# A change to a kernel

A Trainium2 kernel in raw Bass. Each change is traced through the code before it is run; then its result is given, and at the end why.

## The inputs

From the reference program:

~~~python
D_MODEL = 1024
BATCH = 1
SEQ = 512
DEPTH = 2
MEM_LEN = 256
N_EVEN = (DEPTH + 1) // 2
N_ODD = DEPTH // 2
NORM_EPS = 1e-6
RW_HEAD_DIM = 64
RW_DIM = D_MODEL // 2
RW_HEADS = RW_DIM // RW_HEAD_DIM
RW_DECAY_RANK = 64
RW_A_RANK = 64
RW_GATE_RANK = 128
RW_GN_EPS = 64e-5
RW_PROJ = 3 * RW_DIM + RW_DECAY_RANK + RW_A_RANK + RW_GATE_RANK
SSD_HEAD_DIM = 64
SSD_DIM = D_MODEL // 2
SSD_HEADS = SSD_DIM // SSD_HEAD_DIM
SSD_GROUPS = 2
SSD_STATE = 128
SSD_CONV = 3
SSD_CHUNK = 128
SSD_CONV_DIM = SSD_DIM + 2 * SSD_GROUPS * SSD_STATE
SSD_PROJ = SSD_DIM + SSD_CONV_DIM + SSD_HEADS
AB_PROJ = RW_PROJ + SSD_PROJ
AB_OUT = RW_DIM + SSD_DIM
HG_HEADS = 8
HG_KEY_DIM = 128
HG_VAL_DIM = D_MODEL // HG_HEADS
HG_KEY_WIDTH = HG_HEADS * HG_KEY_DIM
HG_VAL_WIDTH = HG_HEADS * HG_VAL_DIM
HG_CHUNK = 64
HG_PROJ = 3 * HG_KEY_WIDTH + 2 * HG_VAL_WIDTH
XA_HEADS = 4
XA_HEAD_DIM = D_MODEL // XA_HEADS
FFN_DIM = ((8 * D_MODEL + 3 * 256 - 1) // (3 * 256)) * 256
~~~

The reference program's inputs, by name, type and shape:

~~~text
x: float32 [1, 512, 1024]
mem: float32 [1, 256, 1024]
mix_norm: float32 [2, 1024]
ab_w_in: float32 [1, 1024, 3336]
ab_w_out: float32 [1, 1024, 1024]
rw_mu: float32 [1, 1792]
rw_w0: float32 [1, 2, 512]
rw_w2: float32 [1, 2, 64, 512]
rw_a0: float32 [1, 512]
rw_a2: float32 [1, 64, 512]
rw_g2: float32 [1, 128, 512]
rw_k_k: float32 [1, 512]
rw_k_a: float32 [1, 512]
rw_r_k: float32 [1, 8, 64]
rw_gn_w: float32 [1, 512]
rw_gn_b: float32 [1, 512]
ssd_conv_w: float32 [1, 3, 1024]
ssd_conv_b: float32 [1, 1024]
ssd_dt_bias: float32 [1, 2, 8]
ssd_a_log: float32 [1, 2, 8]
ssd_d: float32 [1, 8]
ssd_norm_w: float32 [1, 512]
hg_w_in: float32 [1, 1024, 5120]
hg_w_out: float32 [1, 1024, 1024]
hg_norm_w: float32 [1, 1024]
hg_lb: float32 [2, 1024]
xa_norm: float32 [2, 1024]
mem_norm: float32 [2, 1024]
xa_wq: float32 [2, 1024, 1024]
xa_wkv: float32 [2, 1024, 2048]
xa_wo: float32 [2, 1024, 1024]
ffn_norm: float32 [2, 1024]
ffn_w_in: float32 [2, 1024, 5632]
ffn_w_out: float32 [2, 2816, 1024]
final_norm: float32 [1024]
~~~

## The kernel

This version passes the check below. Parts that the changes do not touch are left out, as marked.

~~~python
from contextlib import ExitStack
import numpy as np
import concourse.bass as bass
from concourse import mybir
F32 = mybir.dt.float32
F32R = mybir.dt.float32r
U32 = mybir.dt.uint32
ALU = mybir.AluOpType
ACT = mybir.ActivationFunctionType
AXX = mybir.AxisListType.X
P = 128
D, T, MEM = 1024, 512, 256
KD = D // P
NC = T // P
HD = 64
# ... lines 16 to 18 left out
XS0, B0, C0, Z0, REV0 = 14, 18, 20, 22, 26
HEADS = 8
# ... lines 21 to 28 left out
    at, n = {}, 0
# ... lines 30 to 33 left out
        at[name] = n
# ... lines 35 to 42 left out
        self.sem, self.names, self.next = sem, list(names[self.opened:]), 0
        self.value = {n: j + 1 for j, n in enumerate(self.names)}
        assert len(self.value) == len(self.names), "step names repeat"
    def one(self, name):
        assert self.names[self.next % len(self.names)] == name, (self.names[self.next % len(self.names)], name)
        self.next += 1
        return 1
    def at(self, name, i=0):
        return i * len(self.names) + (self.value[name] + self.opened)
    def passes(self, i):
        assert self.opened
        return i * len(self.names) + 1
class Ring:
    def __init__(self, slots, sems):
        self.slots, self.sems, self.base = slots, sems, [0, 0]
# ... lines 58 to 63 left out
    def at(self, u, n):
        return n * 16 + (self.base[u] + 16)
# ... lines 66 to 71 left out
def fori(engine, n0, n1):
    return engine.Fori(n0, n1)
def build_program(nc, dram, out_d, scratch_d):
    ctx = ExitStack()
    with ctx:
        def sb(name, words):
            return ctx.enter_context(nc.sbuf_tensor(name, [P, words], F32))[:, :]
        banks = [ctx.enter_context(nc.psum_tensor(f"bank{i}", [P, 512], F32))[:, :] for i in range(8)]
# ... lines 80 to 96 left out
        def table(name, width=P, at=0):
            return tab[:, TAB[name] + at:TAB[name] + at + width]
        ident, ones, blk = table("ident"), table("ones"), table("blk")
        def col(name, j=0, n=1):
            return cols[:, COL[name] + j:COL[name] + j + n]
        def chunk(ap, c):
            return ap[:, c * P:(c + 1) * P]
# ... lines 104 to 116 left out
        def hold(engine, name):
            engine.sem_inc(held[name], 1)
# ... lines 119 to 128 left out
        def steps(**named):
            sems = {n: nc.alloc_semaphore(name=n) for n in named}
            taken.extend(sems.values())
            return [Steps(sems[n], v) for n, v in named.items()]
        def area(scope, name, words):
            return scope.enter_context(nc.sbuf_tensor(name, [P, words], F32))[:, :]
# ... lines 135 to 139 left out
        class Projection:
# ... lines 141 to 154 left out
                def one(i, last):
                    for p in range(self.parts):
                        sp.wait_ge(self.lo_s.sem, self.lo_s.at(f"lo{p}", i))
                        if p + 2 < self.parts:
                            self.load(sp, i, p + 2)
                        elif not last:
                            self.load(sp, i + 1, p + 2 - self.parts)
                        elif p % 2 < self.extra:
                            ring.load(sp, self.w, self.passes * self.parts + p % 2, p % 2)
                        elif following is not None:
                            ring.load(sp, following, p % 2, p % 2)
# ... lines 166 to 179 left out
                def one(i, last, function):
                    for p in range(self.parts):
                        within = p + 2 < self.parts
                        if within or not last:
                            engine.wait_ge(self.pe_s.sem, self.pe_s.at(f"tile{p}", i))
                            if within:
                                split(engine, i, p + 2)
                            else:
                                split(engine, i + 1, p + 2 - self.parts)
                        if function and p % self.cuts == self.cuts - 1:
                            engine.wait_ge(self.pe_s.sem, self.pe_s.at(f"tile{p}", i))
                            function(i, p // self.cuts)
# ... lines 192 to 212 left out
            def products(self, pe, p, bank, ready=None):
                w, r, k0 = self.wt[p % 2], self.rhs, p % self.cuts * self.k
                first, last = p % self.cuts == 0, p % self.cuts == self.cuts - 1
# ... lines 216 to 229 left out
                def one(i, emptied):
                    for p in range(self.parts):
                        pe.wait_ge(self.lo_s.sem, self.lo_s.at(f"lo{p}", i))
                        if emptied and p % self.cuts == 0:
                            emptied(p // self.cuts, i - 1)
                        ready = self.ready if emptied is None and p == 0 else None
                        self.products(pe, p, p // self.cuts, ready).then_inc(self.pe_s.sem, self.pe_s.one(f"tile{p}"))
# ... lines 237 to 266 left out
        class NormSource:
            def __init__(self, scope, name, src, rhs, gain, width=T, room=None, squares=None, keep=None, kept=None):
                self.squares, self.kept = squares, kept
                self.src, self.rhs, self.gain, self.width = src, rhs, gain, width
                room = area(scope, name + "_norm", 5 * width) if room is None else room
# ... lines 272 to 372 left out
        def add_to_residual(scope, name, w, rhs, following, source=None, **shape):
# ... lines 374 to 379 left out
            def tile(i, u):
                return xT[:, bass.ds(i * (2 * T) + u * T, T)]
            with nc.Block() as block:
# ... lines 383 to 398 left out
                def _(dve):
                    dve.memset(x_squares, 0.0).then_inc(zero_s.sem, zero_s.one("zero"))
# ... lines 401 to 403 left out
                    dve.wait_ge(zero_s.sem, zero_s.at("zero"))
                    def add(i, u):
                        dve.tensor_tensor(tile(i, u), banks[u], tile(i, u), ALU.add).then_inc(v_s.sem, v_s.one(f"x{u}"))
                        dve.wait_ge(a_s.sem, a_s.at(f"square{u}", i))
                        dve.tensor_tensor(x_squares, square[u], x_squares, ALU.add).then_inc(v_s.sem, v_s.one(f"sum{u}"))
# ... lines 409 to 411 left out
        proj = area(mixer0, "proj0", REV0 * T + 8 * T)
        p3 = proj.rearrange("p (n t) -> p n t", t=T)
# ... lines 414 to 427 left out
        def rwkv_ssd_projection(outer):
            work = area(outer, "ab_work", 5160)
# ... lines 430 to 438 left out
            with ExitStack() as scope:
# ... lines 440 to 452 left out
                with nc.Block() as block:
# ... lines 454 to 473 left out
                    def _(act):
# ... lines 475 to 477 left out
                        def rwkv_tile(i, u):
                            act.wait_ge(v_s.sem, v_s.passes(i))
                            act.activation(raw[u][:, 1:513], banks[u], ACT.Copy).then_inc(act_s.sem, act_s.one(f"raw{u}"))
                        def conv_tile(i, u):
# ... lines 482 to 484 left out
                            act.activation(raw[u][:, 1:513], banks[u], ACT.Copy).then_inc(ac_s.sem, ac_s.one(f"raw{u}"))
# ... lines 486 to 488 left out
                        def z_tile(i, u):
                            act.activation(proj[:, bass.ds(i * (2 * T) + (Z0 + u - 2 * (nrw + nx)) * T, T)], banks[u],
# ... lines 491 to 493 left out
                        act.activation(pr.wt[0].hi_flat, slots[0][:, 0:pr.words], ACT.Copy).then_inc(dth_s.sem, dth_s.one("hi"))
                        act.activation(decay_rate, cols[0:8, COL["alog"]:COL["alog"] + 2], ACT.Exp).then_inc(dta_s.sem, dta_s.one("rate"))
                        act.wait_ge(dtv_s.sem, dtv_s.at("minus"))
                        act.activation(dt_m, dt_m, ACT.Exp).then_inc(dta_s.sem, dta_s.one("exp"))
# ... lines 498 to 500 left out
                    def _(dve):
                        dve.sem_inc(v_s.sem, 1)
                        dve.sem_inc(vc_s.sem, 1)
# ... lines 504 to 507 left out
                        for u in range(2):
                            dve.memset(raw[u][:, 0:1], 0.0).then_inc(set_s.sem, set_s.one(f"zero{2 * u}"))
                            dve.memset(raw[u][:, 513:514], 0.0).then_inc(set_s.sem, set_s.one(f"zero{2 * u + 1}"))
                        dve.tensor_scalar(mu_half, col("mu", 0, 14), 0.5, None, ALU.mult).then_inc(set_s.sem, set_s.one("half"))
                        dve.tensor_scalar(mu_rest, col("mu", 0, 14), -1.0, 1.0, ALU.mult, ALU.add).then_inc(set_s.sem, set_s.one("rest"))
                        dve.wait_ge(set_s.sem, set_s.at("rest"))
                        def rwkv_tile(i, u):
                            j = i * 2 + u
                            half = mu_half[:, bass.ds(j, 1)]
                            dve.wait_ge(act_s.sem, act_s.at(f"raw{u}", i))
                            dve.tensor_scalar(t1[u], raw[u][:, 1:513], mu_rest[:, bass.ds(j, 1)], None,
                                              ALU.mult).then_inc(v_s.sem, v_s.one(f"mid{u}"))
                            dve.wait_ge(v_s.sem, v_s.at(f"mid{u}", i))
                            dve.scalar_tensor_tensor(t2[u], raw[u][:, 0:512], half, t1[u],
                                                     ALU.mult, ALU.add).then_inc(v_s.sem, v_s.one(f"left{u}"))
                            dve.wait_ge(v_s.sem, v_s.at(f"left{u}", i))
                            dve.scalar_tensor_tensor(proj[:, bass.ds(i * (2 * T) + u * T, T)],
                                                     raw[u][:, 2:514], half, t2[u], ALU.mult, ALU.add).then_inc(v_s.sem, v_s.one(f"right{u}"))
                        def conv_tile(i, u):
                            def tap(n):
                                return cols[:, bass.ds(i * 8 + (COL["taps"] + 4 * u + n - 8 * nrw), 1)]
# ... lines 529 to 531 left out
                            dve.tensor_scalar(t1[u], raw[u][:, 1:513], tap(1), tap(3), ALU.mult, ALU.add).then_inc(vc_s.sem, vc_s.one(f"mid{u}"))
                            dve.wait_ge(vc_s.sem, vc_s.at(f"mid{u}", i0))
                            dve.scalar_tensor_tensor(t2[u], raw[u][:, 0:512], tap(0), t1[u],
                                                     ALU.mult, ALU.add).then_inc(vc_s.sem, vc_s.one(f"left{u}"))
                            dve.wait_ge(vc_s.sem, vc_s.at(f"left{u}", i0))
                            dve.scalar_tensor_tensor(conv[u], raw[u][:, 2:514], tap(2), t2[u],
                                                     ALU.mult, ALU.add).then_inc(vc_s.sem, vc_s.one(f"right{u}"))
                        pr.vector(dve, (nrw, rwkv_tile), (nx, conv_tile), (nz, None))
                        dve.wait_ge(dth_s.sem, dth_s.at("hi"))
                        dve.tensor_tensor(pr.wt[0].lo_flat, slots[0][:, 0:pr.words], as_f32(pr.wt[0].hi_flat),
                                          ALU.subtract).then_inc(dtl_s.sem, dtl_s.one("lo"))
                        dve.wait_ge(dtp_s.sem, dtp_s.at("dt"))
                        for d in range(2):
                            dve.tensor_scalar(dt_x[:, d * T:(d + 1) * T], banks[2][0:8, :],
                                                         cols[0:8, COL["dtb"] + d:COL["dtb"] + d + 1], None, ALU.add).then_inc(dtv_s.sem, dtv_s.one(f"x{d}"))
# ... lines 547 to 551 left out
                        for d in range(2):
                            dve.scalar_tensor_tensor(
                                dt[:, d * T:(d + 1) * T], dirs[d](dt_x[:, d * T:(d + 1) * T]), 0.0,
                                dirs[d](dt_m[:, d * T:(d + 1) * T]), ALU.max, ALU.add).then_inc(dtv_s.sem, dtv_s.one(f"dt{d}"))
                        dve.wait_ge(dtv_s.sem, dtv_s.at("dt1"))
                        for d in range(2):
                            dve.tensor_scalar(dt_x[:, d * T:(d + 1) * T], dt[:, d * T:(d + 1) * T],
                                                         decay_rate[:, d:d + 1], None, ALU.mult).then_inc(dtv_s.sem, dtv_s.one(f"la{d}"))
                        dve.wait_ge(dtv_s.sem, dtv_s.at("la1"))
                        dve.wait_ge(loads2, 16)
                        for d in range(2):
                            dve.tensor_tensor_scan(cum[:, d * T:(d + 1) * T], tab[0:8, TAB["reset"]:TAB["reset"] + T],
                                                              dt_x[:, d * T:(d + 1) * T], 0.0, ALU.mult, ALU.add).then_inc(dtv_s.sem, dtv_s.one(f"cum{d}"))
                    @block.gpsimd
                    def _(pool):
                        pool.sem_inc(g_s.sem, 1)
                        source.gpsimd(pool)
                        with fori(pool, 0, nx) as i:
                            for u in range(2):
                                pool.wait_ge(ac_s.sem, ac_s.at(f"silu{u}", i))
                                for name, at, src in (("fwd", XS0, sil[u]), ("rev", REV0, sil[u][:, ::-1])):
                                    pool.tensor_copy(proj[:, bass.ds(i * (2 * T) + (at + u) * T, T)], src).then_inc(g_s.sem, g_s.one(f"{name}{u}"))
                pr.end()
            return dt, cum
        stored_cum = ctx.enter_context(nc.semaphore("cum_stored"))
        with ExitStack() as inner:
            dt_sb, cum_sb = rwkv_ssd_projection(inner)
# ... lines 579 to 634 stand in the diff
                        for c in range(NC):
                            w = d * T + c * P
                            k = (d * NC + c) * 8
                            pe.transpose(banks[0][:, k:k + 8], dt_sb[:, w:w + P], ident[0:8, 0:8])
# ... lines 639 to 784 stand in the diff
            with ExitStack() as scope:
                v_s, a_s, pe_s = steps(
                    gate_vec=["both"] + [f"skip{j}" for j in range(4)] + ["gated", "inverse"] + [f"out{j}" for j in range(4)],
                    gate_act=["square", "root0", "root1"], gate_pe=["sum0", "sum1"])
                with nc.Block() as block:
                    @block.vector
                    def _(dve):
                        dve.tensor_tensor(both.rearrange("p (j t) -> p j t", t=T), h3[:, 0:4, :], h3[:, 4:8, ::-1],
                                                   ALU.add).then_inc(v_s.sem, v_s.one("both"))
                        dve.wait_ge(v_s.sem, v_s.at("both"))
                        for j in range(4):
                            dve.scalar_tensor_tensor(skip[:, j * T:(j + 1) * T], p3[:, XS0 + j, :], col("ssd_d", j),
                                                              both[:, j * T:(j + 1) * T], ALU.mult, ALU.add).then_inc(v_s.sem, v_s.one(f"skip{j}"))
                        dve.wait_ge(v_s.sem, v_s.at("skip3"))
                        dve.tensor_tensor(hT[:, 4 * T:8 * T], skip, proj[:, Z0 * T:(Z0 + 4) * T], ALU.mult).then_inc(v_s.sem, v_s.one("gated"))
                        dve.wait_ge(a_s.sem, a_s.at("root1"))
                        dve.reciprocal(inv, root).then_inc(v_s.sem, v_s.one("inverse"))
                        dve.wait_ge(v_s.sem, v_s.at("inverse"))
                        for j in range(4):
                            dve.scalar_tensor_tensor(h3[:, 4 + j, :], h3[:, 4 + j, :], col("ssd_w", j),
                                                              inv[:, (j // 2) * T:(j // 2 + 1) * T], ALU.mult, ALU.mult).then_inc(v_s.sem, v_s.one(f"out{j}"))
# ... lines 806 to 825 left out
        def rwkv(outer):
            spans = [[xT, 0, 8 * T], [proj, XS0 * T, REV0 * T + 8 * T], [dt_cum, 0, 4 * T],
                     [area(outer, "rw_work", RW_WORDS), 0, RW_WORDS]]
            def take(words):
                for s in spans:
                    if s[1] + words <= s[2]:
                        s[1] += words
                        return s[0][:, s[1] - words:s[1]]
                raise ValueError("no room")
            r_st, v_st, a_t, sg0, sg1, kk, km, b_t = (take(T) for _ in range(8))
            assert spans[0][1] == spans[0][2]
            sg, ka1 = [sg0, sg1], b_t
            low, sq, rk = take(T), take(T), take(T)
            cum, cen, cex, pos, neg, prv = (take(T) for _ in range(6))
            b_i, k_i, v_r = take(T), take(T), take(T)
            x_m = [take(T), take(T)]
            y_m = [take(T), take(T)]
            o_t, osq = take(T), take(T)
            def chunks_of_pairs():
                return take(2 * NC * P).rearrange("p (c w t) -> p c w t", c=NC, w=2)
# ... lines 846 to 848 left out
            x_t = [[take(T), take(T)] for d in range(2)]
            b_tok, k_tok, v_tok = ([take(T) for d in range(2)] for _ in range(3))
            state, added, rhs, sa = (take(P) for _ in range(4))
            vec, mid, carry = take(8), take(4), [take(4), take(4)]
            tanh_ad, gate_in = p3[:, 12, :], p3[:, 13, :]
            y_bank, z_bank, zt_bank = [4, 6], [3, 5], [7, 0]
            turn_bank = [3, 4, 5]
            score_bank = {("ac", 0, 0): 6, ("ac", 0, 1): 7, ("ac", 1, 0): 0, ("ac", 1, 1): 3,
# ... lines 857 to 859 left out
            hs = [slice(h * HD, (h + 1) * HD) for h in heads]
# ... lines 861 to 865 left out
            chain_end = 4 * NC
            def vcol(name):
                return vec[:, RW_VECS.index(name):RW_VECS.index(name) + 1]
            def tile_col(name, ct):
                return cols[:, bass.ds(ct * 8 + (COL["rw"] + RW_VECS.index(name)), 1)]
            def tile_of(ap, ct, first=0):
                return ap[:, bass.ds(ct * T + first * T, T)]
# ... lines 873 to 877 left out
            scores = [f"{m}{h}{q}_%d" for m in ("ac", "be") for h in heads for q in range(2)]
            masked = scores[:3] + ["xa0_%d", "xt0_%d"] + scores[3:5] + ["xa1_%d", "xt1_%d"] + scores[5:]
            with ExitStack() as scope:
                zero_s, pre_a = steps(rw_zero=[f"{m}{d}{h}" for d in range(2) for h in heads for m in ("ac", "be")] + ["y0", "y1"],
                                      rw_pre=["tanh", "gate"])
                i_pe, i_act, i_vec = steps(
                    rw_I_pe=both_dirs(["turn0_%d", "turn1_%d", "turn2_%d"] + scores + ["x0_%d", "x1_%d"]
# ... lines 885 to 901 left out
                f_pe, f_act, f_vec = steps(
                    rw_F_pe=["mean", "var"], rw_F_act=["^", "osq", "oroot"],
                    rw_F_vec=["^", "centre", "oinv", "on", "og", "ob", "res"])
                def wait_chain(engine, ct, d, before):
                    if d:
                        engine.wait_ge(c_pe.sem, c_pe.passes(ct))
                    elif before is not None:
                        engine.wait_ge(c_pe.sem, c_pe.at("o3_0", before))
# ... lines 910 to 936 left out
                with nc.Block() as block:
# ... lines 938 to 988 left out
                    def _(pe):
# ... lines 990 to 1014 left out
                        def slot_I(t, ct, d, before):
                            kind, *which = slot_list[t]
                            prev = ("_0", ct) if d else ("_1", before)
                            if kind == "turn":
                                n, = which
                                src = (b_i, k_i, v_r)[n]
# ... lines 1021 to 1028 left out
                            if kind == "score":
# ... lines 1030 to 1044 left out
                                bank = banks[score_bank[m, h, q]].rearrange("p (c w) -> p c w", c=2)
# ... lines 1046 to 1170 left out
                                act.wait_ge(zero_s.sem, zero_s.at("y1"))
# ... lines 1172 to 1276 left out
                                    dve.wait_ge(zero_s.sem, zero_s.at("y1"))
# ... lines 1278 to 1329 left out
                                dve.tensor_tensor(o_t, o_t, osq, ALU.mult).then_inc(f_vec.sem, f_vec.one("on"))
                            if t == 27:
                                dve.wait_ge(f_vec.sem, f_vec.at("on", ct))
# ... lines 1333 to 1347 left out
        def cross_attention(n, outer):
# ... lines 1349 to 1379 left out
            def in_turn(scores, rest):
                scores(0)
                for h in heads:
                    if h + 1 < len(heads):
                        scores(h + 1)
                    rest(h)
# ... lines 1386 to 1389 left out
            def turned(h):
                return prob_t[h % 2].rearrange("p (b t) -> p b t", b=2)
            with nc.Block() as block:
# ... lines 1393 to 1396 left out
                def _(pe):
                    def scores(h):
# ... lines 1399 to 1426 left out
                def _(dve):
                    def scores(h):
# ... lines 1429 to 1450 left out
                def _(act):
                    def scores(h):
# ... lines 1453 to 1488 left out
                        def tile(i, u):
                            if u == 0:
                                act.wait_ge(v_s.sem, v_s.passes(i))
                                act.activation(silu, banks[0], ACT.Silu).then_inc(a_s.sem, a_s.one("silu"))
                            else:
                                act.wait_ge(v_s.sem, v_s.at("gated", i))
                                act.activation(gated.hi_flat[:, bass.ds(i * T, T)], both, ACT.Copy).then_inc(a_s.sem, a_s.one("hi"))
# ... lines 1496 to 1501 left out
                        def tile(i, u):
                            if u:
                                dve.wait_ge(v_s.sem, v_s.passes(i))
                                dve.wait_ge(a_s.sem, a_s.at("silu", i))
                                dve.tensor_tensor(both, silu, banks[1], ALU.mult).then_inc(v_s.sem, v_s.one("gated"))
                                dve.wait_ge(a_s.sem, a_s.at("hi", i))
                                at = bass.ds(i * T, T)
                                dve.tensor_tensor(gated.lo_flat[:, at], both, as_f32(gated.hi_flat)[:, at],
                                                  ALU.subtract).then_inc(v_s.sem, v_s.one("lo"))
# ... lines 1511 to 1518 left out
        def hgrn_projection(outer):
# ... lines 1520 to 1523 left out
            room = area(outer, "hg_gates", 2 * T + 24)
            sig = [room[:, u * T:(u + 1) * T] for u in range(2)]
            low, rest, top = (room[:, 2 * T + 8 * j:2 * T + 8 * j + 8] for j in range(3))
            a_s, f_s, pre_v, pre_a = steps(hg_emptied=["a0", "a1"], hg_gate=["^", "f0", "f1"],
                                           hg_pre_vec=["top", "d0", "d1", "sum", "inv", "low", "rest"], hg_pre_act=["e0", "e1"])
            with nc.Block() as block:
# ... lines 1530 to 1544 left out
                        def tile(i, u):
                            act.activation(proj1[:, bass.ds(i * (2 * T) + u * T, T)], banks[u], func).then_inc(a_s.sem, a_s.one(f"a{u}"))
# ... lines 1547 to 1553 left out
                def _(dve):
# ... lines 1555 to 1571 left out
                    def gate(d):
                        def tile(i, u):
                            first = (HEADS // 2) * (1 + d)
                            dve.wait_ge(a_s.sem, a_s.at(f"a{u}", i))
                            c = bass.ds(i * 2 + (u - 2 * first), 1)
                            dve.tensor_scalar(proj1[:, bass.ds(i * (2 * T) + u * T, T)], dirs[d](sig[u]), rest[:, c], low[:, c],
                                              ALU.mult, ALU.add).then_inc(f_s.sem, f_s.one(f"f{u}"))
# ... lines 1579 to 1584 left out
        def hgrn(outer):
            nl = len(LEVELS)
            words = 15400
            work = area(outer, "hg_work", words)
            used = [0]
            def take(n):
                used[0] += n
                assert used[0] <= words
                return work[:, used[0] - n:used[0]]
# ... lines 1594 to 1601 left out
            v_bank, k_bank, add_bank, o_bank, norm_bank = 4, 5, 6, [7, 4], [5, 6]
# ... lines 1603 to 1640 left out
            with nc.Block() as block:
# ... lines 1642 to 1716 left out
                                act.activation(ks[p][d], tot[p][d], ACT.Identity, scale=-1.0, bias=col("one")).then_inc(p_act.sem, p_act.one(f"ks_{d}"))
                    run(act, level, tail, prep)
                @block.tensor
                def _(pe):
# ... lines 1721 to 1745 left out
                    def tail(t, h, p):
                        turns = {1: ("v", 0), 2: ("k", 0), 3: ("v", 1), 4: ("k", 1)}
                        if t in turns:
                            m, d = turns[t]
                            src, bank = (i_d[d], v_bank) if m == "v" else (ks[p][d], k_bank)
# ... lines 1751 to 1856 left out
        def final_norm(outer):
            name, src, width, gain = "norm_final", x3, T, "final"
            dst = area(outer, "normed", KD * T).rearrange("p (n t) -> p n t", t=T)
# ... lines 1860 to 1916 left out
def kernel(**inputs):
# ... lines 1918 to 1925 left out
    zero = np.zeros((64, 512), f)
# ... lines 1927 to 1980 left out
    scratch_d = nc.dram_tensor("scratch_cum", (2 * 8 * T,), F32, kind="Internal").ap()
# ... lines 1982 to 1985 left out
~~~

## The check

Each version is built for the chip and then run in the instruction-level simulator with its race detector on. The run must end, and the outputs must be finite and agree with the reference within bounds. A version can fail by a data race, a semaphore race, a deadlock, NaN or inf, wrong values, a read of memory that it has not written, or a refusal by the build. The simulator fills memory that was never written with NaN and refuses most reads of bytes that still belong to an earlier tile.

## Change 1, to the kernel above

~~~diff
--- before.py
+++ after.py
@@ -579,56 +579,52 @@
         hT = area(mixer0, "hT0", KD * T)
         h3 = hT.rearrange("p (n t) -> p n t", t=T)
         def ssd(outer):
-            work, room = area(outer, "ssd_work", 4656), area(outer, "ssd_room", 9 * T)
-            cumb = work[:, 0:2048]
-            xs_st, b_st, c_st = work[:, 2048:3072], work[:, 3072:3584], work[:, 3584:4096]
-            state = work[:, 4112:4368]
-            o = 4368
-            dt_tok, cum_tok, ecum = work[:, o:o + 64], work[:, o + 64:o + 128], work[:, o + 128:o + 192]
-            cum16, dt16, ecum16, eend, wdiff, wexp = (work[:, o + 192 + 16 * j:o + 208 + 16 * j] for j in range(6))
+            PASSES = [(d, g) for d in range(2) for g in range(2)]
+            UNITS = [(d, g, c) for d, g in PASSES for c in range(NC)]
+            room = area(outer, "ssd_room", 27 * T)
             used = [0]
             def take(n):
                 used[0] += n
                 return room[:, used[0] - n:used[0]]
+            cumb = [take(4 * T) for _ in PASSES]
+            state = take(256)
+            dt_tok, cum_tok, ecum = take(64), take(64), take(64)
+            eend, wexp = take(64), take(64)
             dec, mix = [take(T), take(T)], [take(T), take(T)]
             sm, btok = [take(P), take(P)], [take(P), take(P)]
             xdt, xdtw, y2 = [take(256), take(256)], [take(256), take(256)], [take(256), take(256)]
             y1, tmp = take(256), take(256)
             score_bank, turn_bank, y_bank, off_bank, add_bank, back_bank = [0, 1], [2, 7], 3, 4, 5, 6
+            def tile(first, d, n):
+                return p3[:, (REV0 - XS0) * d + first + n, :]
             def h4(ap):
                 return ap.rearrange("p (h w) -> p h w", h=4)
-            def per_head(ap16, c, w):
-                return ap16[:, 4 * c:4 * c + 4].unsqueeze(2).broadcast_to([P, 4, w])
-            pre_pe, pre_v, pre_a = steps(ssd_pre_pe=["tok"], ssd_pre_vec=["dt_tok", "cum_tok"], ssd_pre_act=["ecum"])
-            def each_chunk(names):
-                return [f"{n}{c}" for c in range(NC) for n in names]
-            s_act, s_vec, s_pool = steps(ssd_S_act=["xs", "b", "c", "eend", "wexp"], ssd_S_vec=["zero", "wdiff"],
-                                         ssd_S_pool=["cum16", "dt16", "ecum16"])
-            f_pe, f_act, f_vec, f_pool = steps(
-                ssd_F_pe=each_chunk(["scores", "turned"]), ssd_F_act=each_chunk(["dec", "btok"]),
-                ssd_F_vec=each_chunk(["cap", "sm", "xdt", "xdtw", "mix"]), ssd_F_pool=each_chunk(["dec"]))
-            b_pe, b_act, b_vec = steps(
-                ssd_B_pe=["^"] + each_chunk(["off", "add", "y", "back"]), ssd_B_act=["^"] + each_chunk(["out"]),
-                ssd_B_vec=["^"] + each_chunk(["y1", "hdecay", "hadd", "y2"]))
-            cumb_sem = ctx.enter_context(nc.semaphore("cumb_loaded"))
-            def each_pass(engine, stage, front, back):
-                with fori(engine, 0, 2) as d:
-                    with fori(engine, 0, 2) as g:
-                        it = d * 2 + g
-                        stage(d, g, it)
-                        front(0, it)
-                        for c in range(NC):
-                            if c + 1 < NC:
-                                front(c + 1, it)
-                            back(c, d, g, it)
+            def heads_of(ap, d, g, c):
+                return ap[:, (d * NC + c) * 8 + g * 4:(d * NC + c) * 8 + g * 4 + 4]
+            def per_head(ap, unit, w):
+                return heads_of(ap, *unit).unsqueeze(2).broadcast_to([P, 4, w])
+            def chunk_ends(it):
+                return cumb[it].rearrange("p (h c t) -> p c h t", h=4, t=P)[:, :, :, P - 1]
+            def heads_of_pass(ap, d, g):
+                return ap.rearrange("p (n h) -> p n h", h=8)[:, d * NC:(d + 1) * NC, g * 4:g * 4 + 4]
+            pre_pe, pre_v, pre_a = steps(ssd_pre_pe=["tok"], ssd_pre_vec=["dt_tok", "cum_tok", "state"] + [f"wdiff{i}" for i in range(4)],
+                                         ssd_pre_act=["ecum"] + [f"{n}{i}" for i in range(4) for n in ("eend", "wexp")])
+            f_pe, f_act, f_vec, f_pool = steps(ssd_F_pe=["scores", "turned"], ssd_F_act=["dec", "btok"],
+                                               ssd_F_vec=["cap", "sm", "xdt", "xdtw", "mix"], ssd_F_pool=["dec"])
+            off_pe, b_pe, b_act, b_vec = steps(ssd_off_pe=["off"], ssd_B_pe=["add", "y", "back"], ssd_B_act=["out"],
+                                       ssd_B_vec=["y1", "hdecay", "hadd", "y2"])
+            cumb_sem = [ctx.enter_context(nc.semaphore(f"cumb{i}_loaded")) for i in range(len(PASSES))]
+            def in_turn(front, back):
+                front(0)
+                for w in range(len(UNITS)):
+                    if w + 1 < len(UNITS):
+                        front(w + 1)
+                    back(w)
             with nc.Block() as block:
                 @block.sync
                 def _(sp):
-                    with fori(sp, 0, 2) as d:
-                        with fori(sp, 0, 2) as g:
-                            sp.wait_ge(b_vec.sem, b_vec.passes(d * 2 + g))
-                            sp.dma_start(cumb, scratch_d[bass.ds(d * (8 * T) + g * (4 * T), 4 * T)].partition_broadcast(P)
-                                         ).then_inc(cumb_sem, 16)
+                    for it in range(len(PASSES)):
+                        sp.dma_start(cumb[it], scratch_d[it * 4 * T:(it + 1) * 4 * T].partition_broadcast(P)).then_inc(cumb_sem[it], 16)
                 @block.tensor
                 def _(pe):
                     for d in range(2):
@@ -639,146 +635,127 @@
                             ins = pe.transpose(banks[1][:, k:k + 8], cum_sb[:, w:w + P], ident[0:8, 0:8])
                     ins.then_inc(pre_pe.sem, pre_pe.one("tok"))
                     pe.wait_ge(pre_v.sem, pre_v.at("cum_tok"))
-                    pe.sem_inc(b_pe.sem, 1)
-                    def stage(d, g, it):
-                        pe.wait_ge(b_vec.sem, b_vec.passes(it))
-                        pe.wait_ge(s_act.sem, s_act.at("c", it))
-                    def front(c, it):
-                        u = c % 2
-                        if c >= 2:
-                            pe.wait_ge(f_vec.sem, f_vec.at(f"sm{c - 2}", it))
-                        pe.matmul(banks[score_bank[u]][:, 0:P], chunk(b_st, c), chunk(c_st, c), start=True, stop=True
-                                  ).then_inc(f_pe.sem, f_pe.one(f"scores{c}"))
-                        if c >= 2:
-                            pe.wait_ge(f_vec.sem, f_vec.at(f"xdt{c - 2}", it))
-                            pe.wait_ge(f_act.sem, f_act.at(f"btok{c - 2}", it))
+                    def front(w):
+                        (d, g, c), u = UNITS[w], w % 2
+                        if w >= 2:
+                            pe.wait_ge(f_vec.sem, f_vec.at("sm", w - 2))
+                        pe.matmul(banks[score_bank[u]][:, 0:P], chunk(tile(B0, d, g), c), chunk(tile(C0, d, g), c), start=True, stop=True
+                                  ).then_inc(f_pe.sem, f_pe.one("scores"))
+                        if w >= 2:
+                            pe.wait_ge(f_act.sem, f_act.at("btok", w - 2))
                         bank = banks[turn_bank[u]]
                         for j in range(2):
-                            pe.transpose(chunk(bank, j), chunk(xs_st, NC * j + c), ident)
-                        pe.transpose(chunk(bank, 2), chunk(b_st, c), ident).then_inc(f_pe.sem, f_pe.one(f"turned{c}"))
-                    def back(c, d, g, it):
-                        u = c % 2
+                            pe.transpose(chunk(bank, j), chunk(tile(XS0, d, 2 * g + j), c), ident)
+                        pe.transpose(chunk(bank, 2), chunk(tile(B0, d, g), c), ident).then_inc(f_pe.sem, f_pe.one("turned"))
+                    def back(w):
+                        (d, g, c), u = UNITS[w], w % 2
+                        if w:
+                            pe.wait_ge(b_vec.sem, b_vec.at("hadd", w - 1))
                         if c:
-                            pe.wait_ge(b_vec.sem, b_vec.at(f"hadd{c - 1}", it))
-                        else:
-                            pe.wait_ge(s_vec.sem, s_vec.at("zero", it))
-                        pe.matmul(banks[off_bank][:, 0:256], chunk(c_st, c), state, start=True, stop=True).then_inc(b_pe.sem, b_pe.one(f"off{c}"))
-                        pe.wait_ge(f_vec.sem, f_vec.at(f"xdtw{c}", it))
-                        pe.wait_ge(f_act.sem, f_act.at(f"btok{c}", it))
-                        pe.matmul(banks[add_bank][:, 0:256], btok[u], xdtw[u], start=True, stop=True).then_inc(b_pe.sem, b_pe.one(f"add{c}"))
-                        pe.wait_ge(f_vec.sem, f_vec.at(f"mix{c}", it))
-                        if c:
-                            pe.wait_ge(b_vec.sem, b_vec.at(f"y2{c - 1}", it))
+                            pe.matmul(banks[off_bank][:, 0:256], chunk(tile(C0, d, g), c), state, start=True, stop=True
+                                      ).then_inc(off_pe.sem, off_pe.one("off"))
+                        pe.wait_ge(f_vec.sem, f_vec.at("xdtw", w))
+                        pe.wait_ge(f_act.sem, f_act.at("btok", w))
+                        pe.matmul(banks[add_bank][:, 0:256], btok[u], xdtw[u], start=True, stop=True).then_inc(b_pe.sem, b_pe.one("add"))
+                        pe.wait_ge(f_vec.sem, f_vec.at("mix", w))
+                        if w:
+                            pe.wait_ge(b_vec.sem, b_vec.at("y2", w - 1))
                         for h in range(4):
                             ins = pe.matmul(banks[y_bank][:, h * HD:(h + 1) * HD], chunk(mix[u], h),
                                             xdt[u][:, h * HD:(h + 1) * HD], start=True, stop=True)
-                        ins.then_inc(b_pe.sem, b_pe.one(f"y{c}"))
-                        pe.wait_ge(b_vec.sem, b_vec.at(f"y2{c}", it))
-                        if c:
-                            pe.wait_ge(b_act.sem, b_act.at(f"out{c - 1}", it))
-                        else:
-                            pe.wait_ge(b_act.sem, b_act.passes(it))
+                        ins.then_inc(b_pe.sem, b_pe.one("y"))
+                        pe.wait_ge(b_vec.sem, b_vec.at("y2", w))
+                        if w:
+                            pe.wait_ge(b_act.sem, b_act.at("out", w - 1))
                         for j in range(2):
                             ins = pe.transpose(chunk(banks[back_bank], j), chunk(y2[u], j), ident)
-                        ins.then_inc(b_pe.sem, b_pe.one(f"back{c}"))
-                    each_pass(pe, stage, front, back)
+                        ins.then_inc(b_pe.sem, b_pe.one("back"))
+                    in_turn(front, back)
                 @block.scalar
                 def _(act):
-                    act.sem_inc(b_act.sem, 1)
                     act.wait_ge(pre_v.sem, pre_v.at("cum_tok"))
                     act.activation(ecum, cum_tok, ACT.Exp).then_inc(pre_a.sem, pre_a.one("ecum"))
-                    def stage(d, g, it):
-                        act.wait_ge(b_pe.sem, b_pe.passes(it))
-                        act.wait_ge(b_vec.sem, b_vec.passes(it))
-                        base = d * (12 * T)
-                        act.activation(xs_st, proj[:, bass.ds(base + g * (2 * T) + XS0 * T, 2 * T)], ACT.Copy).then_inc(s_act.sem, s_act.one("xs"))
-                        act.activation(b_st, proj[:, bass.ds(base + g * T + B0 * T, T)], ACT.Copy).then_inc(s_act.sem, s_act.one("b"))
-                        act.activation(c_st, proj[:, bass.ds(base + g * T + C0 * T, T)], ACT.Copy).then_inc(s_act.sem, s_act.one("c"))
-                        act.wait_ge(cumb_sem, it * 16 + 16)
-                        ends = cumb.rearrange("p (h c t) -> p c h t", h=4, t=P)[:, :, :, P - 1]
-                        act.activation(eend.rearrange("p (c h) -> p c h", h=4), ends, ACT.Exp).then_inc(s_act.sem, s_act.one("eend"))
-                        act.wait_ge(s_vec.sem, s_vec.at("wdiff", it))
-                        act.activation(wexp, wdiff, ACT.Exp).then_inc(s_act.sem, s_act.one("wexp"))
-                    def front(c, it):
-                        u = c % 2
-                        act.wait_ge(f_vec.sem, f_vec.at(f"cap{c}", it))
-                        act.activation(dec[u], dec[u], ACT.Exp).then_inc(f_act.sem, f_act.one(f"dec{c}"))
-                        act.wait_ge(f_vec.sem, f_vec.at(f"xdt{c}", it))
-                        if c >= 2:
-                            act.wait_ge(b_pe.sem, b_pe.at(f"add{c - 2}", it))
-                        act.activation(btok[u], chunk(banks[turn_bank[u]], 2), ACT.Copy).then_inc(f_act.sem, f_act.one(f"btok{c}"))
-                    def back(c, d, g, it):
-                        act.wait_ge(b_pe.sem, b_pe.at(f"back{c}", it))
-                        act.activation(h3[:, bass.ds(d * 4 + g * 2, 2), c * P:(c + 1) * P],
+                    for it, (d, g) in enumerate(PASSES):
+                        act.wait_ge(cumb_sem[it], 16)
+                        act.activation(heads_of_pass(eend, d, g), chunk_ends(it), ACT.Exp).then_inc(pre_a.sem, pre_a.one(f"eend{it}"))
+                        act.wait_ge(pre_v.sem, pre_v.at(f"wdiff{it}"))
+                        act.activation(heads_of_pass(wexp, d, g), heads_of_pass(wexp, d, g), ACT.Exp).then_inc(pre_a.sem, pre_a.one(f"wexp{it}"))
+                    def front(w):
+                        u = w % 2
+                        act.wait_ge(f_vec.sem, f_vec.at("cap", w))
+                        act.activation(dec[u], dec[u], ACT.Exp).then_inc(f_act.sem, f_act.one("dec"))
+                        act.wait_ge(f_vec.sem, f_vec.at("xdt", w))
+                        if w >= 2:
+                            act.wait_ge(b_pe.sem, b_pe.at("add", w - 2))
+                        act.activation(btok[u], chunk(banks[turn_bank[u]], 2), ACT.Copy).then_inc(f_act.sem, f_act.one("btok"))
+                    def back(w):
+                        d, g, c = UNITS[w]
+                        act.wait_ge(b_pe.sem, b_pe.at("back", w))
+                        act.activation(h3[:, d * 4 + g * 2:d * 4 + g * 2 + 2, c * P:(c + 1) * P],
                                        banks[back_bank][:, 0:256].rearrange("p (j t) -> p j t", t=P),
-                                       ACT.Copy).then_inc(b_act.sem, b_act.one(f"out{c}"))
-                    each_pass(act, stage, front, back)
+                                       ACT.Copy).then_inc(b_act.sem, b_act.one("out"))
+                    in_turn(front, back)
                 @block.gpsimd
                 def _(pool):
-                    def stage(d, g, it):
-                        pool.wait_ge(b_vec.sem, b_vec.passes(it))
-                        pool.wait_ge(pre_a.sem, pre_a.at("ecum"))
-                        hold(pool, "pool")
-                        for name, dst, src in (("cum16", cum16, cum_tok), ("dt16", dt16, dt_tok), ("ecum16", ecum16, ecum)):
-                            pool.tensor_copy(dst.rearrange("p (c h) -> p c h", h=4),
-                                             src.rearrange("p (n h) -> p n h", h=8)[:, bass.ds(d * 4, 4), bass.ds(g * 4, 4)]
-                                             ).then_inc(s_pool.sem, s_pool.one(name))
-                        pool.wait_ge(cumb_sem, it * 16 + 16)
-                        pool.wait_ge(s_pool.sem, s_pool.at("cum16", it))
-                    def front(c, it):
-                        if c >= 2:
-                            pool.wait_ge(f_vec.sem, f_vec.at(f"mix{c - 2}", it))
-                        pool.tensor_tensor(h4(dec[c % 2]), h4(cumb)[:, :, c * P:(c + 1) * P], per_head(cum16, c, P),
-                                           ALU.subtract).then_inc(f_pool.sem, f_pool.one(f"dec{c}"))
-                    def back(c, d, g, it):
-                        pass
-                    each_pass(pool, stage, front, back)
+                    pool.wait_ge(pre_v.sem, pre_v.at("cum_tok"))
+                    for w, (d, g, c) in enumerate(UNITS):
+                        it = w // NC
+                        if c == 0:
+                            pool.wait_ge(cumb_sem[it], 16)
+                        if w >= 2:
+                            pool.wait_ge(f_vec.sem, f_vec.at("mix", w - 2))
+                        pool.tensor_tensor(h4(dec[w % 2]), h4(cumb[it])[:, :, c * P:(c + 1) * P], per_head(cum_tok, (d, g, c), P),
+                                           ALU.subtract).then_inc(f_pool.sem, f_pool.one("dec"))
                 @block.vector
                 def _(dve):
-                    dve.sem_inc(b_vec.sem, 1)
                     dve.wait_ge(pre_pe.sem, pre_pe.at("tok"))
                     dve.tensor_copy(dt_tok, banks[0][:, 0:64]).then_inc(pre_v.sem, pre_v.one("dt_tok"))
                     dve.tensor_copy(cum_tok, banks[1][:, 0:64]).then_inc(pre_v.sem, pre_v.one("cum_tok"))
-                    def stage(d, g, it):
-                        dve.wait_ge(b_pe.sem, b_pe.passes(it))
-                        dve.memset(state, 0.0).then_inc(s_vec.sem, s_vec.one("zero"))
-                        dve.wait_ge(s_pool.sem, s_pool.at("ecum16", it))
-                        dve.wait_ge(cumb_sem, it * 16 + 16)
-                        ends = cumb.rearrange("p (h c t) -> p c h t", h=4, t=P)[:, :, :, P - 1]
-                        dve.tensor_tensor(wdiff.rearrange("p (c h) -> p c h", h=4), ends,
-                                          cum16.rearrange("p (c h) -> p c h", h=4), ALU.subtract).then_inc(s_vec.sem, s_vec.one("wdiff"))
-                    def front(c, it):
-                        u = c % 2
-                        dve.wait_ge(f_pool.sem, f_pool.at(f"dec{c}", it))
-                        dve.tensor_scalar(dec[u], dec[u], 0.0, None, ALU.min).then_inc(f_vec.sem, f_vec.one(f"cap{c}"))
-                        dve.wait_ge(f_pe.sem, f_pe.at(f"scores{c}", it))
-                        if c >= 2:
-                            dve.wait_ge(f_vec.sem, f_vec.at(f"mix{c - 2}", it))
-                        dve.tensor_tensor(sm[u], banks[score_bank[u]][:, 0:P], table("incl"), ALU.mult).then_inc(f_vec.sem, f_vec.one(f"sm{c}"))
-                        dve.wait_ge(f_pe.sem, f_pe.at(f"turned{c}", it))
-                        if c >= 2:
-                            dve.wait_ge(b_pe.sem, b_pe.at(f"y{c - 2}", it))
-                        dve.tensor_tensor(h4(xdt[u]), h4(banks[turn_bank[u]][:, 0:256]), per_head(dt16, c, HD), ALU.mult).then_inc(f_vec.sem, f_vec.one(f"xdt{c}"))
-                        dve.wait_ge(s_act.sem, s_act.at("wexp", it))
-                        dve.wait_ge(f_vec.sem, f_vec.at(f"xdt{c}", it))
-                        dve.tensor_tensor(h4(xdtw[u]), h4(xdt[u]), per_head(wexp, c, HD), ALU.mult).then_inc(f_vec.sem, f_vec.one(f"xdtw{c}"))
-                        dve.wait_ge(f_act.sem, f_act.at(f"dec{c}", it))
-                        dve.tensor_tensor(h4(mix[u]), h4(dec[u]), sm[u].unsqueeze(1).broadcast_to([P, 4, P]), ALU.mult).then_inc(f_vec.sem, f_vec.one(f"mix{c}"))
-                    def back(c, d, g, it):
-                        u = c % 2
-                        dve.wait_ge(b_pe.sem, b_pe.at(f"off{c}", it))
-                        if c:
-                            dve.wait_ge(b_vec.sem, b_vec.at(f"y2{c - 1}", it))
-                        dve.tensor_tensor(h4(y1), h4(banks[off_bank][:, 0:256]), per_head(ecum16, c, HD), ALU.mult).then_inc(b_vec.sem, b_vec.one(f"y1{c}"))
-                        dve.tensor_tensor(h4(tmp), h4(state), per_head(eend, c, HD), ALU.mult).then_inc(b_vec.sem, b_vec.one(f"hdecay{c}"))
-                        dve.wait_ge(b_pe.sem, b_pe.at(f"add{c}", it))
-                        dve.wait_ge(b_vec.sem, b_vec.at(f"hdecay{c}", it))
-                        dve.tensor_tensor(state, banks[add_bank][:, 0:256], tmp, ALU.add).then_inc(b_vec.sem, b_vec.one(f"hadd{c}"))
-                        dve.wait_ge(b_pe.sem, b_pe.at(f"y{c}", it))
-                        if c >= 2:
-                            dve.wait_ge(b_pe.sem, b_pe.at(f"back{c - 2}", it))
-                        dve.tensor_tensor(y2[u], banks[y_bank][:, 0:256], y1, ALU.add).then_inc(b_vec.sem, b_vec.one(f"y2{c}"))
-                    each_pass(dve, stage, front, back)
+                    dve.memset(state, 0.0).then_inc(pre_v.sem, pre_v.one("state"))
+                    dve.wait_ge(pre_v.sem, pre_v.at("state"))
+                    for it, (d, g) in enumerate(PASSES):
+                        dve.wait_ge(cumb_sem[it], 16)
+                        dve.tensor_tensor(heads_of_pass(wexp, d, g), chunk_ends(it), heads_of_pass(cum_tok, d, g),
+                                          ALU.subtract).then_inc(pre_v.sem, pre_v.one(f"wdiff{it}"))
+                    def front(w):
+                        unit, u = UNITS[w], w % 2
+                        dve.wait_ge(f_pool.sem, f_pool.at("dec", w))
+                        dve.tensor_scalar(dec[u], dec[u], 0.0, None, ALU.min).then_inc(f_vec.sem, f_vec.one("cap"))
+                        dve.wait_ge(f_pe.sem, f_pe.at("scores", w))
+                        if w >= 2:
+                            dve.wait_ge(f_vec.sem, f_vec.at("mix", w - 2))
+                        dve.tensor_tensor(sm[u], banks[score_bank[u]][:, 0:P], table("incl"), ALU.mult).then_inc(f_vec.sem, f_vec.one("sm"))
+                        dve.wait_ge(f_pe.sem, f_pe.at("turned", w))
+                        if w >= 2:
+                            dve.wait_ge(b_pe.sem, b_pe.at("y", w - 2))
+                        dve.tensor_tensor(h4(xdt[u]), h4(banks[turn_bank[u]][:, 0:256]), per_head(dt_tok, unit, HD), ALU.mult).then_inc(f_vec.sem, f_vec.one("xdt"))
+                        if w == 0:
+                            dve.wait_ge(pre_a.sem, pre_a.at("wexp3"))
+                        dve.wait_ge(f_vec.sem, f_vec.at("xdt", w))
+                        dve.tensor_tensor(h4(xdtw[u]), h4(xdt[u]), per_head(wexp, unit, HD), ALU.mult).then_inc(f_vec.sem, f_vec.one("xdtw"))
+                        dve.wait_ge(f_act.sem, f_act.at("dec", w))
+                        dve.tensor_tensor(h4(mix[u]), h4(dec[u]), sm[u].unsqueeze(1).broadcast_to([P, 4, P]), ALU.mult).then_inc(f_vec.sem, f_vec.one("mix"))
+                    def back(w):
+                        unit, u = UNITS[w], w % 2
+                        first = unit[2] == 0
+                        if not first:
+                            dve.wait_ge(off_pe.sem, off_pe.at("off", w // NC * (NC - 1) + unit[2] - 1))
+                        if w:
+                            dve.wait_ge(b_vec.sem, b_vec.at("y2", w - 1))
+                        if first:
+                            dve.memset(y1, 0.0).then_inc(b_vec.sem, b_vec.one("y1"))
+                            dve.memset(tmp, 0.0).then_inc(b_vec.sem, b_vec.one("hdecay"))
+                        else:
+                            dve.tensor_tensor(h4(y1), h4(banks[off_bank][:, 0:256]), per_head(ecum, unit, HD), ALU.mult).then_inc(b_vec.sem, b_vec.one("y1"))
+                            dve.tensor_tensor(h4(tmp), h4(state), per_head(eend, unit, HD), ALU.mult).then_inc(b_vec.sem, b_vec.one("hdecay"))
+                        dve.wait_ge(b_pe.sem, b_pe.at("add", w))
+                        dve.wait_ge(b_vec.sem, b_vec.at("hdecay", w))
+                        dve.tensor_tensor(state, banks[add_bank][:, 0:256], tmp, ALU.add).then_inc(b_vec.sem, b_vec.one("hadd"))
+                        dve.wait_ge(b_pe.sem, b_pe.at("y", w))
+                        if w >= 2:
+                            dve.wait_ge(b_pe.sem, b_pe.at("back", w - 2))
+                        dve.tensor_tensor(y2[u], banks[y_bank][:, 0:256], y1, ALU.add).then_inc(b_vec.sem, b_vec.one("y2"))
+                    in_turn(front, back)
         def ssd_gate(outer):
             both, skip, sq = (area(outer, "gate_" + n, 4 * T) for n in ("both", "skip", "square"))
             root, inv = (area(outer, "gate_" + n, 2 * T) for n in ("root", "inverse"))
~~~

### Trace

1. The diff, in order.
- Hunk 1, memory: `ssd_work` (4656 words) and `ssd_room` (9T) become one `ssd_room` of 27T. There are four `cumb` tiles, full 64-column `eend` and `wexp`, and no `xs_st`, `b_st`, `c_st`, `cum16`, `dt16`, `ecum16` or `wdiff`.
- Hunk 1, helpers: `tile`, `heads_of`, `per_head`, `chunk_ends`, `heads_of_pass`, `in_turn`.
- Hunk 1, semaphores: `s_*` and every `"^"` go; `off_pe` and four `cumb_sem` arrive. The sync block issues four DMAs without waits.
- Hunk 2: PE reads `p3` directly and skips `off` when c is 0. ACT computes all `eend`/`wexp` first. Pool loses its copies and `hold(pool, "pool")`. DVE clears `state` once and uses memsets of `y1`, `tmp` at chunk 0.

2. Does `take` stay inside 27T = 13824 words? The takes are 8192 for `cumb`, 256 for `state`, 5 × 64 = 320, 4 × 512 = 2048, 4 × 128 = 512, 6 × 256 = 1536, and 2 × 256 = 512. The sum is 13376, inside the area. The old areas held 4656 + 4608 = 9264 words, so the partition grows by 4560 words, 18240 bytes. The total depends on left-out allocations. The printed `proj` (69632 bytes), `hT0` (16384) and the new room (55296) make 141312; the Trainium skill's SBUF page gives about 208 KiB usable, 212992 bytes. The rest cannot be summed.

3. Indices of the direct reads. `tile(first, d, n)` gives 12d + first + n. For d=0: xs 14..17, B 18..19, C 20..21. For d=1: xs 26..29, B 30..31, C 32..33. `proj` has 34 tiles, so 33 is the last. The old stage read from `d * (12 * T)` plus the same offsets. The pool loop in the projection writes both `XS0` and `REV0` ranges, in an earlier block. The operands remain F32 in SBUF.

4. Is the DRAM slice right, and who fills it? `it*4*T` equals the old `d*8T + g*4T`; the last end is 16T = 8192, the size of `scratch_d`. The store of `cum` is in left-out lines. The old first load waited only for `passes(0)` = 1, which DVE's opening `sem_inc` met, so no store ordering came from that wait. Each DMA has its own destination and semaphore, and every consumer waits for 16 on that semaphore, as the DMA page asks.

5. Preamble counts. `pre_v`: dt_tok 1, cum_tok 2, state 3, wdiff0..3 4..7. `pre_a`: ecum 1, then eend0 2, wexp0 3, up to wexp3 9; the list comprehension runs i outside n, matching the issue order. DVE waits for 3 before reading `cum_tok` in wdiff. ACT waits wdiff{it} before the in-place Exp. DVE never waits for ACT until `wexp3` at w=0, so no cycle forms. `wexp3` = 9 also covers all `eend` and `ecum`, which DVE reads later. Shapes are [P,4,4] on all operands: `chunk_ends` gives c,h and `heads_of_pass` gives n,h. The columns (d·4+c)·8+g·4 match the transposes' `k`.

6. Pool. It waits `cum_tok` and `cumb_sem[it]` at c=0, then `mix` of w-2. For w=2 that is `f_vec` 0·5+5 = 5; for w=15, 13·5+5 = 70. The mix follows cap and ACT's exp on the same `dec` slot, so all users of the slot are finished. All tensors are in SBUF, legal for GpSimd. The removed `hold` increments a `held` semaphore; its other uses are left out, and no printed line waits on it.

7. PE front. `score_bank` for w is freed by `sm` w-2. The old wait for `xdt` w-2 before the transposes is gone. Can PE overwrite the turn bank while DVE reads it? PE waits for `btok` w-2, and ACT issues that copy only after `f_vec.at("xdt", w-2)`. Both readers are done, transitively. For w=2, `btok` 0 is `f_act` value 2. Banks 0 and 1 are also the `dt`/`cum` transposes; PE waits `cum_tok` before front(0).

8. Back, first units. w=0: PE issues add (b_pe 1), y (2), back (3). DVE skips off, memsets `y1` (b_vec 1) and `tmp` (2), waits add and hdecay, writes `state` (3), waits y, writes `y2[0]` (4). At w=1 PE waits hadd 0 = 3 and runs off from `state`; DVE waits off index 0 = 1, and y2(0) = 4 before reading `state` itself. Same-engine dependencies are thus waited for, as the VectorE page requires.

9. A pass boundary, w=4. PE waits hadd 3 = 15 before add, so bank 5 has been read. DVE waits y2(3) = 16, which covers the readers of `y1` and `tmp`, then memsets both. hadd(4) overwrites `state`: its last PE reader is off(3), which DVE waited for at w=3. At w=5 DVE waits off index 1·3+1-1 = 3, value 4; PE has then issued offs for w=1,2,3,5, the fourth being w=5. At w=15: 9+2 = 11, value 12, the last off.

10. Is skipping off exact? With zero state the old `y1` was 0 and `tmp` 0; the memsets give the same. Bank 4 is read only when c > 0, after a fresh off. Its previous reader, `y1`, precedes the waited hadd of w-1.

11. Remaining slot reuse. `xdt[u]` waits y(w-2), which in b_pe also follows add(w-2), freeing `xdtw[u]` and, for mix, `mix[u]`. `btok[u]` waits add(w-2). `y2[u]` waits back(w-2). Bank 3 waits y2(w-1); bank 6 waits out(w-1). `sm[u]` waits mix(w-2), and mix reads `sm` after the wait on xdt, a later count of the same semaphore.

12. Does the order front(w+1), back(w) lock? ACT front(2) needs add(0), and PE back(0) precedes PE front(2). PE back(0) needs y2(0), in DVE back(0), which follows DVE front(1); that needs ACT dec(1), in ACT front(1) before ACT back(0). PE front(2) needs `sm` 0 and `btok` 0, both in fronts already passed. At the end front is skipped and back(15) needs only earlier values. No cycle appears.

13. Semaphore use. Each step semaphore is incremented by one engine, and counts stay at 80 or less for `f_vec`. Fifteen semaphores replace fourteen, four in `ctx` rather than one. The outputs `h3[:, 4d+2g : +2]` reach 4+2+2 = 8, the last tile.

14. Weighing: no fault is met on the printed lines. The riskiest new access is PE's overwrite of the turn bank without its own `xdt` wait; `act.wait_ge(f_vec.sem, f_vec.at("xdt", w))` ahead of the btok copy closes it. What remains open is the 18240 bytes of growth against an unseen total, and the left-out meaning of `held`. The forecast is a pass.

Verdict before the run: it passes the check (chance of passing: 80 in 100).

### Result

The version passed the check.

## Why change 1 passed

A near version failed with a semaphore race:

~~~text
SemaphoreRace: Activation (I-1324) waits for semaphore $138 ssd_B_pe >= 16, which can be met by PE (I-1014) (incremented it to 13), PE (I-1017) (incremented it to 14), PE (I-1023) (incremented it to 15), PE (I-1027) (incremented it to 16) and also by PE (I-1014) (incremented it to 13), PE (I-1017) (incremented it to 14), PE (I-1023) (incremented it to 15), PE (I-1035) (incremented it to 17): on hardware the wait may pass after either.
~~~

From that version to this one:

~~~diff
--- before.py
+++ after.py
@@ -612,5 +612,5 @@
             f_pe, f_act, f_vec, f_pool = steps(ssd_F_pe=["scores", "turned"], ssd_F_act=["dec", "btok"],
                                                ssd_F_vec=["cap", "sm", "xdt", "xdtw", "mix"], ssd_F_pool=["dec"])
-            b_pe, b_act, b_vec = steps(ssd_B_pe=["off", "add", "y", "back"], ssd_B_act=["out"],
+            off_pe, b_pe, b_act, b_vec = steps(ssd_off_pe=["off"], ssd_B_pe=["add", "y", "back"], ssd_B_act=["out"],
                                        ssd_B_vec=["y1", "hdecay", "hadd", "y2"])
             cumb_sem = [ctx.enter_context(nc.semaphore(f"cumb{i}_loaded")) for i in range(len(PASSES))]
@@ -654,7 +654,5 @@
                         if c:
                             pe.matmul(banks[off_bank][:, 0:256], chunk(tile(C0, d, g), c), state, start=True, stop=True
-                                      ).then_inc(b_pe.sem, b_pe.one("off"))
-                        else:
-                            pe.sem_inc(b_pe.sem, b_pe.one("off"))
+                                      ).then_inc(off_pe.sem, off_pe.one("off"))
                         pe.wait_ge(f_vec.sem, f_vec.at("xdtw", w))
                         pe.wait_ge(f_act.sem, f_act.at("btok", w))
@@ -741,5 +739,6 @@
                         unit, u = UNITS[w], w % 2
                         first = unit[2] == 0
-                        dve.wait_ge(b_pe.sem, b_pe.at("off", w))
+                        if not first:
+                            dve.wait_ge(off_pe.sem, off_pe.at("off", w // NC * (NC - 1) + unit[2] - 1))
                         if w:
                             dve.wait_ge(b_vec.sem, b_vec.at("y2", w - 1))
~~~

The easiest place to break is a pass boundary: PE skips `off` at c = 0, yet later waits must still count correctly.

In the near version `b_pe` held `off`, `add`, `y`, `back`, so back(3) brought it to 16. At w = 4 the skipped `off` became `pe.sem_inc(b_pe.sem, b_pe.one("off"))`, value 17. The message says ACT's wait for 16 can be met by I-1027 or, without it, by I-1035. By these counts I-1035 is that bare increment and I-1027 the last transpose of back(3). Between them PE waits for `sm`, `btok` and hadd(3), none of which proves back(3) finished.

The message shows what the checker refuses: the increment to 17, which the wait did not count, is ordered neither after the wait nor after the increments that the wait counted. The PSUM page of the Trainium skill gives the mechanism: semaphore ops run on the sequencer, which waits only until earlier instructions are dispatched. On a chip ACT could then copy bank 6 early (not run).

Here `b_pe` is raised only by matmuls and transposes, and the TensorE page says MATMULs complete in program order. `off` has its own `off_pe`, raised only when c > 0. DVE's index `w // NC * (NC - 1) + unit[2] - 1` gives 0 at w = 1, 3 at w = 5 and 11 at w = 15, matching three increments a pass.

The trace in hindsight. The forecast was right. Steps 8, 9 and 10 decided it: the `off` count per pass, the memsets at c = 0 and the boundary waits recount correctly.

Step 13 is incomplete. "Each step semaphore is incremented by one engine" also holds for the near version's `b_pe`, so it could not separate the two; what closes the risk is that no bare `sem_inc` on `b_pe` remains, which the trace did not say.

Step 2's space total, step 4's store of `cum` and step 6's `held` rested on left-out lines. The pass settles that the build finds room and that the simulator raises no objection to the other two.

To carry over. When a PE instruction is skipped on some trips, check whether a bare `sem_inc` stands in for its count on a semaphore that matmuls also raise: it can land before an earlier matmul finishes. If the count moves to its own semaphore, recount the wait's index across the skipped trips.
